# A change to a kernel

A Trainium2 kernel in raw Bass for eight cores. Each change is traced through the code before it is run; then its result is given, and at the end why.

## The inputs

From the reference program:

~~~python
D_MODEL = 1024
BATCH = 8
SEQ = 2048
DEPTH = 4
DEC_BATCH = 128
DEC_SEQ = 1
PAST_LEN = 16384
PAGE_SIZE = 128
CONV_WIDTH = D_MODEL // 2
CONV_HEADS = 8
CONV_K = 3
SSM_WIDTH = D_MODEL // 2
SSM_GROUP = 16
SSM_GROUPS = SSM_WIDTH // SSM_GROUP
SSM_STATE = 64
_FF_RAW = (8 * D_MODEL + 2) // 3
D_FF = ((_FF_RAW + 255) // 256) * 256
N_IN = 3 * CONV_WIDTH + SSM_WIDTH + 2 * D_MODEL
RMS_EPS = 1e-6
DT_MIN = 1e-3
DT_MAX = 1e-1
kernel_name = "gated_conv_s5_hybrid_step"
def setup_inputs(seed: int = 0) -> dict:
    key = jax.random.key(seed)
    ks = jax.random.split(key, 32)
    f32 = jnp.float32
    nrm = lambda k, s, sc: jax.random.normal(k, s, f32) * sc
    lam_im_base = jnp.pi * jnp.arange(SSM_STATE, dtype=f32)
    return {
        "x_prompt": nrm(ks[0], (BATCH, SEQ, D_MODEL), 1.0),
        "x_sample": nrm(ks[1], (DEC_BATCH, DEC_SEQ, D_MODEL), 1.0),
        "state_conv": nrm(ks[2], (DEPTH, DEC_BATCH, CONV_K - 1, CONV_WIDTH), 1.0),
        "state_ssm_re": nrm(ks[3], (DEPTH, DEC_BATCH, SSM_GROUPS, SSM_STATE), 0.5),
        "state_ssm_im": nrm(ks[4], (DEPTH, DEC_BATCH, SSM_GROUPS, SSM_STATE), 0.5),
        "norm1_g": 1.0 + nrm(ks[5], (DEPTH, D_MODEL), 0.02),
        "w_in": nrm(ks[6], (DEPTH, D_MODEL, N_IN), D_MODEL ** -0.5),
        "conv_w": nrm(ks[7], (DEPTH, CONV_K, CONV_WIDTH), CONV_K ** -0.5),
        "conv_b": nrm(ks[8], (DEPTH, CONV_WIDTH), 0.01),
        "ssm_lam_re": -0.5 + nrm(ks[9], (DEPTH, SSM_GROUPS, SSM_STATE), 0.01),
        "ssm_lam_im": lam_im_base + nrm(ks[10], (DEPTH, SSM_GROUPS, SSM_STATE), 0.01),
        "ssm_log_dt": jax.random.uniform(ks[11], (DEPTH, SSM_GROUPS), f32,
                                         math.log(DT_MIN), math.log(DT_MAX)),
        "ssm_b_re": nrm(ks[12], (DEPTH, SSM_GROUPS, SSM_STATE, SSM_GROUP), (2 * SSM_GROUP) ** -0.5),
        "ssm_b_im": nrm(ks[13], (DEPTH, SSM_GROUPS, SSM_STATE, SSM_GROUP), (2 * SSM_GROUP) ** -0.5),
        "ssm_c_re": nrm(ks[14], (DEPTH, SSM_GROUPS, SSM_GROUP, SSM_STATE), SSM_STATE ** -0.5),
        "ssm_c_im": nrm(ks[15], (DEPTH, SSM_GROUPS, SSM_GROUP, SSM_STATE), SSM_STATE ** -0.5),
        "ssm_d": nrm(ks[16], (DEPTH, SSM_WIDTH), 1.0),
        "w_glu": nrm(ks[17], (DEPTH, SSM_WIDTH, SSM_WIDTH), SSM_WIDTH ** -0.5),
        "b_glu": nrm(ks[18], (DEPTH, SSM_WIDTH), 0.01),
        "w_branch": nrm(ks[19], (DEPTH, CONV_WIDTH + SSM_WIDTH, D_MODEL), (D_MODEL // 2) ** -0.5),
        "w_out": nrm(ks[20], (DEPTH, D_MODEL, D_MODEL), (2 * DEPTH * D_MODEL) ** -0.5),
        "norm2_g": 1.0 + nrm(ks[21], (DEPTH, D_MODEL), 0.02),
        "w_gate_up": nrm(ks[22], (DEPTH, D_MODEL, 2 * D_FF), D_MODEL ** -0.5),
        "w_down": nrm(ks[23], (DEPTH, D_FF, D_MODEL), (2 * DEPTH * D_FF) ** -0.5),
        "final_g": 1.0 + nrm(ks[24], (D_MODEL,), 0.02),
    }
~~~

## The kernel

This version passes the check below. Parts that the changes do not touch are left out, as marked.

~~~python
import math
from contextlib import ExitStack
import numpy as np
import concourse.bass as bass
import concourse.mybir as mybir
from concourse.bass_utils import run_bass_kernel_spmd
F32 = mybir.dt.float32
BF16 = mybir.dt.bfloat16
ALU = mybir.AluOpType
AF = mybir.ActivationFunctionType
D = 1024
DEPTH = 4
NS = 16
# ... lines 14 to 16 left out
NCOL = 1040
# ... lines 18 to 22 left out
NIT = 2 * DEPTH
FFN_PASSES = ((0, 12), (12, 10))
BLOCKS = ([(0, 512), (512, 512)], [(0, 384), (384, 384), (768, 256 + NS)])
NSLOT = 5
NSCR = 8
YA, YS, UT = 0, 4, 8
MT = [4, 5, 6, 7, 12, 13, 14, 15]
def unit_table():
    u = []
    def win(tag, *c):
# ... lines 33 to 50 stand in the diff
        for t in range(t0, t0 + nt):
            u.append(("fgu", "w_gate_up", 0, 8, [(128 * t, 128), (DFF + 128 * t, 128)]))
        for j in range(8):
            u.append(("fd", "w_down", t0, nt, [(128 * j, 128)]))
    return u
UNITS = unit_table()
NU = len(UNITS)
ULEN = [kt * sum(n for _, n in cols) for (_, _, _, kt, cols) in UNITS]
UOFF = [sum(ULEN[:i]) for i in range(NU)]
WLEN = sum(ULEN)
# ... lines 61 to 67 stand in the diff
    def mark(self, kind, *key, by=1):
        self.n[kind] = self.n.get(kind, 0) + by
        self.at[(kind,) + key] = self.n[kind]
        return self.sems[kind], by
class Waits:
    def __init__(self, eng, counts, counting):
        self.eng, self.counts, self.counting, self.seen = eng, counts, counting, {}
    def wait_ge(self, kind, *key):
        if self.counting:
            return
        v = self.counts.at[(kind,) + key]
        if self.seen.get(kind, 0) < v:
            self.seen[kind] = v
            self.eng.wait_ge(self.counts.sems[kind], v)
class Counting:
    def then_inc(self, sem, by):
        return self
    def wait_ge(self, sem, v):
        return self
    def matmul(self, *a, **k):
        return self
# ... lines 89 to 98 left out
    def tensor_copy(self, *a, **k):
        return self
# ... lines 101 to 110 left out
def build():
    nc = bass.Bass("TRN2", target_bir_lowering=False, dynamic_dma_scratch_size=4096)
    def din(name, shape):
        return nc.dram_tensor(name, list(shape), F32, kind="ExternalInput").ap()
    def dout(name, shape):
        return nc.dram_tensor(name, list(shape), F32, kind="ExternalOutput").ap()
# ... lines 117 to 132 left out
    chd = nc.dram_tensor("chd", [5, DEPTH, 4, 2, 2, 4, 64], F32, kind="Internal").ap()
    es = ExitStack()
    def sb(name, shape, dt=F32):
        return es.enter_context(nc.sbuf_tensor(name, list(shape), dt))
    X = sb("X", [128, 8, NCOL])
    H = sb("H", [128, 8, NCOL], BF16)
    R = sb("R", [128, 16, NCOL], BF16)
# ... lines 140 to 144 left out
    HBF = sb("HBF", [128, 2, 2, 4, 129], BF16)
    V = sb("V", [128, 16, 2, 128], BF16)
    VS = sb("VS", [128, 16, NS], BF16)
    WBF = sb("WBF", [128, 2, 2, 16, 128], BF16)
    CAF = sb("CAF", [128, 2, 16, 9, 32], BF16)
    KF = sb("KF", [128, 16, 256], BF16)
    BXB = sb("BXB", [128, 2, 16, 32], BF16)
# ... lines 152 to 156 left out
    IDF = sb("IDF", [128, 128])
    ID32 = sb("ID32", [128, 32])
    ONESB = sb("ONESB", [128, 128], BF16)
# ... lines 160 to 162 left out
    SSTB = sb("SSTB", [128, 2, 16, NS], BF16)
    SNEW = sb("SNEW", [128, 2, 16, NS])
    SCV = sb("SCV", [128, 2, 4, NS])
    CINS = sb("CINS", [128, 4, NS])
    PS = es.enter_context(nc.psum_tensor("ps", [128, 8, 512], F32))
    CH = R[:, 0:2, :].rearrange("p a b -> p (a b)").bitcast(F32)[:, 0:640].rearrange("p (z c) -> p z c", z=10)
# ... lines 169 to 175 left out
    mark = counts.mark
    state = {"counting": True}
    BANK = {}
    SLOT = {}
    UNIT_END = {}
    def bc(ap, dims, off=0):
        return bass.AP(ap.tensor, ap.offset + off, [list(ap.ap[0])] + [list(x) for x in dims])
# ... lines 183 to 189 left out
    def has_s(it):
        return it // DEPTH == SAMPLE_HALF
    def x_loaded(W, half, b, c0, n, kt):
        W.wait_ge(f"lx{b}{kt // 4}", half)
        if c0 + n > 1024:
            W.wait_ge("lxs", half)
# ... lines 196 to 215 left out
    def tensor(e):
        W = Waits(e, counts, state["counting"])
        rel = {}
        st = {"u": 0, "banks": list(range(8)), "i": 0}
        def take(b):
            if b in rel:
                W.wait_ge(*rel[b])
            return b
        def ring():
            st["i"] = (st["i"] + 1) % len(st["banks"])
            return take(st["banks"][st["i"]])
        def unit(tag):
            i = st["u"]
            ui = i % NU
            assert UNITS[ui][0] == tag, (tag, UNITS[ui])
            st["u"] = i + 1
            slot = i % NSLOT
            W.wait_ge(f"w{slot}", i)
            kt = UNITS[ui][3]
            return i, RING[:, slot, 0:ULEN[ui]].rearrange("p (k c) -> p k c", k=kt), kt
        def proj(w, mt, src, kts, c0, n, emptied, *key):
            b = ring()
            BANK[key] = b
            for i, (kw, ks) in enumerate(kts):
                ins = e.matmul(PS[:, b, 0:n], lhsT=w[1][:, kw, mt * 128:(mt + 1) * 128], rhs=src[:, ks, c0:c0 + n],
                               start=i == 0, stop=i == len(kts) - 1)
            ins.then_inc(*mark("proj", *key))
            rel[b] = emptied
            UNIT_END[w[0]] = ("proj",) + key
        def by_row(outs, n_id, b, c0, n, banks, mid=None):
            for bk in banks:
                take(bk)
            for k in range(8):
# ... lines 249 to 251 left out
                for (w, mt, key, emptied), bk in zip(outs, banks):
                    ins = e.matmul(PS[:, bk, 0:n], lhsT=w[1][:, k, mt * 128:(mt + 1) * 128], rhs=H[:, k, c0:c0 + n],
                                   start=k == 0, stop=k == 7)
                    if k == 7:
                        ins.then_inc(*mark("proj", *key))
# ... lines 257 to 259 left out
        def sums(n_id, b, c0, n, bk=None):
            bk = ring() if bk is None else take(bk)
            BANK["sum", n_id, b] = bk
            for kt in range(8):
                W.wait_ge("sq", n_id, b, kt)
                ins = e.matmul(PS[:, bk, 0:n], lhsT=ONESB[:], rhs=H[:, kt, c0:c0 + n], start=kt == 0, stop=kt == 7)
            ins.then_inc(*mark("sum", n_id, b))
            rel[bk] = ("rstd", n_id, b, 0)
        def kf_taps(it, r):
            bk = take(7)
            W.wait_ge("caf", it, 7, 1)
            W.wait_ge("bxb", it, 1)
            for i in range(2):
                q = 2 * r + i
                for ri in range(2):
                    for s4 in range(4):
                        ins = e.matmul(PS[32 * s4:32 * s4 + 32, bk, 256 * i + 32 * s4:256 * i + 256], lhsT=BXB[:, ri, q, :],
                                       rhs=CAF[:, ri, q, 0:8 - s4, :], start=i == 0 and ri == 0, stop=ri == 1,
                                       tile_position=(0, 32 * s4), skip_group_check=True)
            ins.then_inc(*mark("kfp", it, r))
            rel[bk] = ("kfd", it, r)
        H8 = [(k, k) for k in range(8)]
        def state_in(it, f):
            for bk in (0, 1):
# ... lines 284 to 290 stand in the diff
                    for hs in range(2):
                        c = 256 * (rg % 2) + 128 * ri
                        ins = e.matmul(PS[:, rg // 2, c:c + 128], lhsT=WBF[:, hs, ri, q, :], rhs=V[:, q, hs, :],
                                       start=rg % 2 == 0 and ri == 0 and hs == 0, stop=hs == 1, skip_group_check=True)
            ins.then_inc(*mark("ssm", it, f, "b"))
            for bk in (0, 1):
                rel[bk] = ("scan", it, f, "v2")
        def state_out(it, f):
            hb = f % 2
            for bk in (2, 3):
                take(bk)
            W.wait_ge("kfd", it, 7)
            for rg in range(4):
                q = 4 * f + rg
                c = 256 * (rg % 2)
                e.matmul(PS[:, 2 + rg // 2, c:c + 256], lhsT=KF[:, q, 0:128], rhs=V[:, q, :, :], start=rg % 2 == 0, stop=False, skip_group_check=True)
                e.matmul(PS[:, 2 + rg // 2, c + 128:c + 256], lhsT=KF[:, q, 128:256], rhs=V[:, q, 0, :], start=False, stop=False, skip_group_check=True)
            W.wait_ge("caf", it, 8, 1)
            W.wait_ge("hbf", it, f, 1)
            for rg in range(4):
                q = 4 * f + rg
                for hj in range(2):
                    for ri in range(2):
                        c = 256 * (rg % 2) + 128 * hj
                        ins = e.matmul(PS[:, 2 + rg // 2, c:c + 128], lhsT=CAF[:, ri, q, 4 * hj + 1:4 * hj + 5, :], rhs=HBF[:, hb, ri, rg, 0:128],
# ... lines 316 to 322 stand in the diff
            W.wait_ge("vs", it, 3)
            for q in range(16):
                for ri in range(2):
                    ins = e.matmul(PS[:, 0, 256 * ri + NS * q:256 * ri + NS * q + NS], lhsT=WBF[:, 1, ri, q, :], rhs=VS[:, q, :],
                                   start=q == 0 and ri == 0, stop=True, skip_group_check=True)
            ins.then_inc(*mark("ssm", it, "sb"))
            rel[0] = ("snew", it)
            for q in range(16):
                e.matmul(PS[:, 2, NS * q:NS * q + NS], lhsT=KF[:, q, 0:128], rhs=VS[:, q, :], start=q == 0, stop=False, skip_group_check=True)
            W.wait_ge("sstb", it)
            for q in range(16):
                for ri in range(2):
                    ins = e.matmul(PS[96:128, 2, NS * q:NS * q + NS], lhsT=CAF[:, ri, q, 1, :], rhs=SSTB[:, ri, q, :],
                                   start=False, stop=ri == 1, tile_position=(0, 96), skip_group_check=True)
            ins.then_inc(*mark("ssm", it, "sy"))
            rel[2] = ("ys", it, "s", 3)
        def conv_in(it, w, f, b, c0, n):
            W.wait_ge("h", 2 * it, b, 7)
            proj(w, 0, H, H8, c0, n, ("cin", it, f, b), it, "c", f, b)
            proj(w, 1, H, H8, c0, n, ("vcp", it, f, b), it, "v", f, b)
        def gates(it, w, j, b, c0, n):
            proj(w, 0, H, H8, c0, n, ("gate", it, j, b, 0), it, "ga", j, b)
            proj(w, 1, H, H8, c0, n, ("gate", it, j, b, 1), it, "gs", j, b)
        def tail(it, what, ws, kts, n_id):
            blks = blocks(it)
            for b, (c0, n) in enumerate(blks):
                for i, j in enumerate(TAILJ):
                    if i == 2 and b:
                        sums(n_id, b - 1, *blks[b - 1])
                    w, mt = ws[i]
                    last_in = ("m", it, 7, b) if what == "wo" else ("g", it, FFN_PASSES[1][0] + FFN_PASSES[1][1] - 1, b)
                    W.wait_ge(*last_in)
# ... lines 355 to 360 stand in the diff
            for b, (c0, n) in enumerate(blks):
                by_row([(wz[f // 2], f % 2, (it, "u", f, b), ("ut", it, f, b)) for f in range(4)], 2 * it, b, c0, n, (4, 5, 6, 7),
                       first_sums if b == 0 else None)
# ... lines 364 to 410 stand in the diff
                    proj(wbr, j % 2, R, [(4 + k, UT + k) for k in range(4)], c0, n, ("m", it, j, b, "b"), it, "ob", j, b)
        def wout(it):
            blks = blocks(it)
            kts = [(k, MT[k]) for k in range(8)]
            for jh in range(2):
                w = unit("wo")
                for b, (c0, n) in enumerate(blks):
                    W.wait_ge("m", it, 7, b)
                    for mt in range(2):
                        proj(w, mt, R, kts, c0, n, ("x", it, "wo", 2 * jh + mt, b), it, "wo", 2 * jh + mt, b)
            ws = [unit("wo"), unit("wo")]
            tail(it, "wo", [(ws[0], 0), (ws[0], 1), (ws[1], 0), (ws[1], 1)], kts, 2 * it + 1)
        def ffn(it):
            blks = blocks(it)
            nb = len(blks)
# ... lines 426 to 458 left out
        def parameters():
            for z in range(10):
                bk = 5 + z // 4
# ... lines 462 to 464 left out
                ins = e.matmul(PS[0:64, bk, 128 * (z % 4):128 * (z % 4) + 128], lhsT=CH[:, z, :], rhs=IDF[:], start=True, stop=True)
                rel[bk] = ("pv", "tp")
            ins.then_inc(*mark("par"))
        W.wait_ge("msk")
        st["banks"] = list(range(4))
        for b, (c0, n) in enumerate(blocks(0)):
# ... lines 471 to 473 left out
        for it in range(NIT):
            blks = blocks(it)
            nb = len(blks)
# ... lines 477 to 488 left out
    def scalar(e):
        W = Waits(e, counts, state["counting"])
        rel = {}
        def act(out, in_, func, **kw):
            return e.activation(out=out, in_=in_, func=func, **kw)
        def slot(i, emptied, *key):
            if i in rel:
                W.wait_ge(*rel[i])
            rel[i] = emptied
            SLOT[key] = i
            return i
        def norm(it, which, n_id, b, c0, n):
            W.wait_ge("msk")
            act(EPSC[:, 2:3], EPSC[:, 0:1], AF.Ln)
            half, l = half_of(it)
# ... lines 504 to 518 left out
            act(SCR[:, i, 0:n], PS[:, BANK["sum", n_id, b], 0:n], AF.Ln, bias=EPSC[:, 0:1], scale=1.0 / D).then_inc(*mark("rstd", n_id, b, 0))
            W.wait_ge("rstd", n_id, b, 0)
            act(SCR[:, i, 0:n], SCR[:, i, 0:n], AF.Exp, scale=-0.5).then_inc(*mark("rstd", n_id, b, 1))
        def tables(it):
# ... lines 523 to 526 left out
            for f in range(4):
                for hs in (1, 0):
                    for g2 in range(2):
                        yield ("cm", it, "w", f, hs)
                        W.wait_ge("cm", it, "w", f, hs)
                        act(WBF[:, hs, :, 4 * f:4 * f + 4, 64 * g2:64 * g2 + 64], w[1 - hs].rearrange("p z (q x) -> p z q x", q=4), AF.Copy,
                            scale=MG2[:, g2:g2 + 1]).then_inc(*mark("wbf", it, f, hs, g2))
# ... lines 534 to 538 left out
            for m in range(9):
                src = stc if m == 0 else w[m % 2]
                for g2 in range(2):
# ... lines 542 to 544 left out
                    act(CAF[h, :, :, m, 16 * g2:16 * g2 + 16], v4(src)[h], AF.Copy).then_inc(*mark("caf", it, m, g2))
        def kf_taps(it, r):
            W.wait_ge("kfp", it, r)
            act(KF[:, 2 * r:2 * r + 2, 128:256], PS[:, 7, :].rearrange("p (q c) -> p q c", q=2)[:, :, 128:256], AF.Copy).then_inc(*mark("kfa", it, r, 3))
            for s4 in range(3):
                h = slice(32 * s4, 32 * s4 + 32)
                act(KF[h, 2 * r:2 * r + 2, 32 * s4 + 32:128], PS[h, 7, :].rearrange("p (q c) -> p q c", q=2)[:, :, 32 * s4 + 32:128],
                    AF.Copy).then_inc(*mark("kfa", it, r, s4))
        def mixer(it):
            half, l = half_of(it)
            blks = blocks(it)
            nb = len(blks)
# ... lines 557 to 559 left out
            def v_copy(f, b, c0, n):
                i = slot(b, ("cin", it, f, b), it, "v", f, b)
                W.wait_ge("proj", it, "v", f, b)
                act(SCR[:, i, 0:n], PS[:, BANK[it, "v", f, b], 0:n], AF.Copy).then_inc(*mark("vcp", it, f, b))
            def taps_begin(f):
                i = 4 + 2 * (f % 2)
                slot(i, ("ya", it, f, nb - 1), it, "acc", f)
                slot(i + 1, ("ya", it, f, nb - 1), it, "acc+", f)
                acc = bass.AP(SCR[:].tensor, SCR[:, i, :].offset, [list(SCR[:].ap[0]), [1, NCOL]])
                ncol = 1040 if has_s(it) else 1024
                for b in range(nb):
                    W.wait_ge("cin", it, f, b)
# ... lines 572 to 588 stand in the diff
                    act(at, PS[:, BANK[it, name, j, b], 0:n], AF.Sigmoid).then_inc(*mark("gate", it, j, b, g))
            for b, (c0, n) in enumerate(blks):
                for f in range(4):
                    W.wait_ge("proj", it, "u", f, b)
                    act(R[:, UT + f, c0:c0 + n], PS[:, BANK[it, "u", f, b], 0:n], AF.Copy).then_inc(*mark("ut", it, f, b))
                v_copy(0, b, c0, n)
            if it == 0:
                for _ in tables(0):
                    pass
# ... lines 598 to 630 stand in the diff
            st = {"k": 0, "step": 0}
            g = tables(it + 1) if it + 1 < NIT else None
            nxt = next(g) if g is not None else None
            def step():
                nonlocal nxt
                st["step"] += 1
                for _ in range(2):
                    if nxt is not None and STEP.get(nxt, 999) < st["step"] - 1:
                        nxt = next(g, None)
            def silu(t, b, c0, n):
                i = slot(st["k"] % 5 + 3, ("g", it, t, b), it, "silu", t, b)
                st["k"] += 1
                W.wait_ge("proj", it, "g", t, b)
                act(SCR[:, i, 0:n], PS[:, BANK[it, "g", t, b], 0:n], AF.Silu).then_inc(*mark("silu", it, t, b))
# ... lines 645 to 664 left out
        def parameters():
# ... lines 666 to 668 left out
            W.wait_ge("msk")
# ... lines 670 to 677 left out
        for b, (c0, n) in enumerate(blocks(0)):
            norm(0, "n1", 0, b, c0, n)
        for it in range(NIT):
# ... lines 681 to 693 left out
    def vector(e):
        W = Waits(e, counts, state["counting"])
        st = {"v": 0}
        def tt(out, a, b, op):
            return e.tensor_tensor(out=out, in0=a, in1=b, op=op)
# ... lines 699 to 705 left out
        def norm(it, which, n_id, b, c0, n, kts=range(8)):
            half, l = half_of(it)
# ... lines 708 to 710 left out
            for kt in kts:
# ... lines 712 to 714 left out
                dst = X if which == "fg" else H
                m = mark("fgx", it, b, kt) if which == "fg" else mark("h", n_id, b, kt)
                stt(dst[:, kt, c0:c0 + n], X[:, kt, c0:c0 + n], pcol(name[0], name[1] + kt), SCR[:, i, 0:n], ALU.mult, ALU.mult).then_inc(*m)
        def add_x(it, what, j, b, c0, n):
# ... lines 719 to 724 left out
            tt(X[:, j, c0:c0 + n], X[:, j, c0:c0 + n], PS[:, BANK[it, what, j, b], 0:n], ALU.add).then_inc(*mark("x", it, what, j, b))
        def tables(it):
# ... lines 727 to 832 left out
            tt(PRS[:, 3, :].rearrange("p (q c) -> p q c", q=16), bc(ID32[:, 0:1], [[0, 16], [1, 32]]), bc(PT[:, r0:r0 + 1], [[1, 16], [0, 32]]),
               ALU.mult).then_inc(*mark("dd", it))
        def kf_skip(it, r):
            W.wait_ge("dd", it)
            W.wait_ge("kfa", it, r, 2)
            for s4 in range(4):
                h = slice(32 * s4, 32 * s4 + 32)
                m = mark("kfd", it, r) if s4 == 3 else own()
                tt(KF[h, 2 * r:2 * r + 2, 32 * s4:32 * s4 + 32], PS[h, 7, :].rearrange("p (q c) -> p q c", q=2)[:, :, 32 * s4:32 * s4 + 32],
                   PRS[h, 3, :].rearrange("p (q c) -> p q c", q=16)[:, 2 * r:2 * r + 2, :], ALU.add).then_inc(*m)
        def mixer(it):
            half, l = half_of(it)
            blks = blocks(it)
            nb = len(blks)
            sample = has_s(it)
            def cin(f):
                if f:
                    W.wait_ge("tap", it, f - 1)
                elif it:
                    W.wait_ge("tap", it - 1, 3)
                for b, (c0, n) in enumerate(blks):
                    cin1(f, b, c0, n)
            def cin1(f, b, c0, n):
                W.wait_ge("proj", it, "c", f, b)
                W.wait_ge("vcp", it, f, b)
                if f:
                    W.wait_ge("acc", it, f - 1)
                elif it:
                    W.wait_ge("acc", it - 1, 3)
                tt(CIN[:, 256 + c0:256 + c0 + n], PS[:, BANK[it, "c", f, b], 0:n], SCR[:, SLOT[it, "v", f, b], 0:n], ALU.mult).then_inc(*mark("cin", it, f, b))
            def taps(f):
# ... lines 864 to 867 left out
                W.wait_ge("cin", it, f, nb - 1)
# ... lines 869 to 875 left out
                if sample:
# ... lines 877 to 879 left out
                    e.tensor_copy(CINS[:, f, :], CIN[:, 1280:1296]).then_inc(*mark("tap", it, f, "s"))
# ... lines 881 to 884 left out
                stt(acc[:, 0:1024], CIN[:, 0:1024], w0, acc[:, 0:1024], ALU.mult, ALU.add).then_inc(*mark("tap", it, f))
            def ya(f):
                acc = bass.AP(SCR[:].tensor, SCR[:, SLOT[it, "acc", f], :].offset, [list(SCR[:].ap[0]), [1, NCOL]])
                done()
                W.wait_ge("tap", it, f)
                for b, (c0, n) in enumerate(blks):
                    W.wait_ge("proj", it, "zb", f, b)
                    tt(R[:, YA + f, c0:c0 + n], acc[:, c0:c0 + n], PS[:, BANK[it, "zb", f, b], 0:n], ALU.mult).then_inc(*mark("ya", it, f, b))
            def scan(f):
# ... lines 894 to 903 left out
                W.wait_ge("ssm", it, f, "b")
# ... lines 905 to 913 left out
            def scan_rest(f):
# ... lines 915 to 920 left out
                if f > 1:
                    W.wait_ge("ssm", it, f - 2, "y", 1)
                e.tensor_copy(HBF[:, hb, :, :, 0:1], HC[:, l, :, qs].rearrange("p r (q o) -> p r q o", o=1)).then_inc(*own())
                W.wait_ge("scan", it, f, "g1")
                for ri in range(2):
                    for q in range(4):
                        e.tensor_tensor_scan(
                            out=GS[:, ri, q, :], data0=bc(AB[:, 6, 16 * l + 4 * f + q:16 * l + 4 * f + q + 1], [[0, 128]]), data1=GS[:, ri, q, :],
                            initial=HC[:, l, ri, 4 * f + q:4 * f + q + 1], op0=ALU.mult, op1=ALU.add).then_inc(*own())
# ... lines 930 to 941 left out
            def sample_ssm():
                ar = bc(AB[:, 0, 16 * l:16 * l + 16], [[1, 16], [0, NS]])
                ai = bc(AB[:, 1, 16 * l:16 * l + 16], [[1, 16], [0, NS]])
                t1 = PRS[:, 0, 0:256].rearrange("p (q t) -> p q t", t=NS)
                t2 = PRS[:, 0, 256:512].rearrange("p (q t) -> p q t", t=NS)
                W.wait_ge("sst", l)
                W.wait_ge("scan", it, 3, "end")
                if l:
                    W.wait_ge("ssn", it - 1)
                for ri in range(2):
                    tt(t1, SST[:, ri], ar, ALU.mult).then_inc(*own())
                    tt(t2, SST[:, 1 - ri], ai, ALU.mult).then_inc(*own())
                    done()
                    tt(SNEW[:, ri], t1, t2, ALU.subtract if ri == 0 else ALU.add).then_inc(*own())
                    done()
                W.wait_ge("ssm", it, "sb")
# ... lines 958 to 987 stand in the diff
                W.wait_ge("proj", it, "oa", j, b)
                tt(ga, ga, PS[:, BANK[it, "oa", j, b], 0:n], ALU.mult).then_inc(*mark("m", it, j, b, "a"))
                W.wait_ge("proj", it, "ob", j, b)
# ... lines 991 to 998 stand in the diff
                    pass
# ... lines 1000 to 1019 stand in the diff
                    tt(R[:, UT + mo, c0:c0 + n], R[:, YS + mo, c0:c0 + n], SCR[:, SLOT[it, "sig", b, mo], 0:n], ALU.mult).then_inc(*mark("utg", it, b, mo))
            for j in range(8):
                for b, (c0, n) in enumerate(blks):
                    merge(j, b, c0, n)
        def tail(it, what, which, n_it, n_id):
            blks = blocks(it)
            nb = len(blks)
# ... lines 1027 to 1040 left out
        def ffn(it):
            blks = blocks(it)
            nb = len(blks)
# ... lines 1044 to 1050 left out
            def glu(t, t0, b, c0, n):
# ... lines 1052 to 1054 left out
                tt(R[:, t - t0, c0:c0 + n], SCR[:, i, 0:n], PS[:, BANK[it, "up", t, b], 0:n], ALU.mult).then_inc(*mark("g", it, t, b))
            for pi, (t0, nt) in enumerate(FFN_PASSES):
                k0 = 0
                if pi == 0:
# ... lines 1059 to 1062 left out
                for t in range(t0 + k0, t0 + nt):
                    for b, (c0, n) in enumerate(blks):
                        glu(t, t0, b, c0, n)
                        step()
                if pi == 1 and g is not None:
                    for _ in g:
# ... lines 1069 to 1079 stand in the diff
                return v[:, 64 * z:64 * z + 64]
            lr, li, ld = col(0), col(1), col(2)
            dt, a, th, e1, x1, x2, c0, s0, c1, s1, den, nr, u1, u2 = (col(z) for z in range(3, 17))
            def one(out, p, q, op):
                done()
                tt(out, p, q, op).then_inc(*own())
# ... lines 1086 to 1144 left out
            e.tensor_copy(TP[:, 0:8, :], PS[0:64, 5:7, :].rearrange("p b (z c) -> p (b z) c", z=4)).then_inc(*own())
            e.tensor_copy(TP[:, 8:10, :], PS[0:64, 7, 0:256].rearrange("p (z c) -> p z c", z=2)).then_inc(*mark("pv", "tp"))
        W.wait_ge("msk")
# ... lines 1148 to 1151 left out
        for b, (c0, n) in enumerate(blocks(0)):
            norm(0, "n1", 0, b, c0, n)
        for it in range(NIT):
# ... lines 1155 to 1170 left out
    def gpsimd(e):
        W = Waits(e, counts, state["counting"])
        def load_unit(i):
            slot, ui, l = i % NSLOT, i % NU, i // NU % DEPTH
            if i >= NSLOT:
                W.wait_ge(*UNIT_END.get(i - NSLOT, ("proj", 0)))
            e.dma_start(out=RING[:, slot, 0:ULEN[ui]], in_=wseq[l, :, UOFF[ui]:UOFF[ui] + ULEN[ui]]).then_inc(*mark(f"w{slot}", i, by=16))
# ... lines 1178 to 1180 left out
        e.memset(IDF[:], 0.0).then_inc(*mark("msk", "id"))
        W.wait_ge("msk", "id")
        e.affine_select(out=IDF[:], in_=IDF[:], pattern=[[-1, 128]], compare_op=ALU.not_equal, fill=1.0, base=0, channel_multiplier=1).then_inc(*mark("msk", "aff"))
# ... lines 1184 to 1190 left out
        e.memset(KF[:], 0.0).then_inc(*mark("msk"))
        for i in range(NSLOT, NIT * NU):
            load_unit(i)
    def sync(e):
        W = Waits(e, counts, state["counting"])
        def load_x(half, b, c0, n):
            n_ = min(n, 1024 - c0)
            for kh in range(2):
                e.dma_start(out=X[:, 4 * kh:4 * kh + 4, c0:c0 + n_], in_=xp[half, :, 4 * kh:4 * kh + 4, c0:c0 + n_]).then_inc(*mark(f"lx{b}{kh}", half, by=16))
            if n_ < n:
                e.dma_start(out=X[:, :, 1024:1040], in_=xs[:, :, :]).then_inc(*mark("lxs", half, by=16))
        def prep_loads(it):
# ... lines 1203 to 1212 left out
            for f in range(4):
# ... lines 1214 to 1218 left out
                for s4 in range(4):
                    e.dma_start(out=PRS[32 * s4:32 * s4 + 32, 0, :], in_=bc4(chd, 4 * 16384 + o, [[512, 2], [0, 16], [1, 512]])).then_inc(*mark("pa4", it, f, by=16))
                if f:
                    W.wait_ge("wbf", it, f - 1, 0, 1)
                for s4 in range(4):
                    e.dma_start(out=PRS[32 * s4:32 * s4 + 32, 2, :], in_=bc4(chd, (3 - s4) * 16384 + o, [[512, 2], [0, 16], [1, 512]])).then_inc(*mark("pw", it, f, by=16))
        def bc4(t, off, dims):
            return bass.AP(t.tensor, t.offset + off, [list(x) for x in dims])
        def sample_in(it):
            l = it % DEPTH
            if l:
                W.wait_ge("snew", it - 1)
                W.wait_ge("sstb", it - 1)
                W.wait_ge("tap", it - 1, 3)
                W.wait_ge("scs0", it - 1)
            e.dma_start(out=SST[:], in_=sst_in[l]).then_inc(*mark("sst", l, by=16))
            e.dma_start(out=SCV[:], in_=scv_in[l]).then_inc(*mark("scv", l, by=16))
            W.wait_ge("scv", l)
            e.dma_start(out=sconv_o[l, :, 0], in_=SCV[:, 1]).then_inc(*mark("scs0", it, by=16))
        def sample_out(it):
            l = it % DEPTH
            W.wait_ge("tap", it, 3, "s")
            e.dma_start(out=sconv_o[l, :, 1], in_=CINS[:]).then_inc(*mark("scs1", it, by=16))
            W.wait_ge("snew", it)
            e.dma_start(out=ssn_o[l], in_=SNEW[:]).then_inc(*mark("ssn", it, by=16))
        e.dma_start(out=AB[:, 4:7, :], in_=lam_in[:, :, :]).then_inc(*mark("lam", by=16))
        e.dma_start(out=PT[:], in_=pt_in[:, :]).then_inc(*mark("pt", by=16))
        for b, (c0, n) in enumerate(blocks(0)):
            load_x(0, b, c0, n)
        W.wait_ge("pv", "tp")
        for z in range(10):
            m, ri = z // 2, z % 2
            for g2 in range(2):
                dst = bc4(chd, m * 16384 + ri * 256 + g2 * 512, [[1024, 16], [64, 4], [1, 64]])
                e.dma_start(out=dst, in_=TP[:, z, 64 * g2:64 * g2 + 64]).then_inc(*mark("chd", 0, by=16))
        prep_loads(0)
        for it in range(NIT):
            half, l = half_of(it)
# ... lines 1257 to 1285 left out
    for _ in range(2):
# ... lines 1287 to 1356 left out
~~~

## The check

Each version is built for the chip and then run in the instruction-level simulator with its race detector on. The run must end, and the outputs must be finite and agree with the reference within bounds. A version can fail by a data race, a semaphore race, a deadlock, NaN or inf, wrong values, a read of memory that it has not written, or a refusal by the build. The simulator fills memory that was never written with NaN and refuses most reads of bytes that still belong to an earlier tile.

## Change 1, to the kernel above

~~~diff
--- before.py
+++ after.py
@@ -33,18 +33,18 @@
         u.append((tag, "w_in", 0, 8, list(c)))
     for f0 in range(2):
         win("zu", (1536 + 256 * f0, 256))
-    for f0 in range(2):
-        win("cv", (512 + 256 * f0, 128), (1024 + 256 * f0, 128))
-        win("zb", (256 * f0, 256))
-        win("cv", (640 + 256 * f0, 128), (1152 + 256 * f0, 128))
-    for j in range(2):
+    for f in range(4):
+        win("cv", (512 + 128 * f, 128), (1024 + 128 * f, 128))
+        if f % 2 == 0:
+            win("zb", (128 * f, 256))
+    for j in range(3):
         win("gg", (2048 + 128 * j, 128), (3072 + 128 * j, 128))
     u.append(("glu", "w_glu", 0, 4, [(0, 512)]))
     for j in range(8):
-        if j < 6:
-            win("gg", (2048 + 128 * (j + 2), 128), (3072 + 128 * (j + 2), 128))
         if j % 2 == 0:
             u.append(("wb", "w_branch", 0, 8, [(128 * j, 256)]))
+        if j < 5:
+            win("gg", (2048 + 128 * (j + 3), 128), (3072 + 128 * (j + 3), 128))
     for jh in range(4):
         u.append(("wo", "w_out", 0, 8, [(256 * jh, 256)]))
     for (t0, nt) in FFN_PASSES:
@@ -61,7 +61,7 @@
 KINDS = ("proj", "ssm", "sum", "kfp", "par",
          "ut", "vcp", "acc", "ys", "gate", "sig", "silu", "sq", "rstd", "wbf", "bxb", "caf", "kfa", "sstb", "pex",
          "v", "cin", "tap", "ya", "h", "x", "utg", "m", "g", "hbf", "scan", "tw", "cm", "kfd", "fgx", "snew", "pv",
-         "msk", "vu", "vs", "ysc", "dd")
+         "msk", "vu", "vs", "dd")
 class Counts:
     def __init__(self, sems):
         self.sems, self.at, self.n = sems, {}, {}
@@ -284,7 +284,7 @@
                 take(bk)
             for hs in range(2):
                 W.wait_ge("wbf", it, 3, hs, 1)
-            W.wait_ge("vu", it, 15)
+            W.wait_ge("vu", it, 7, 3)
             for rg in range(4):
                 q = 4 * f + rg
                 for ri in range(2):
@@ -316,7 +316,7 @@
                                        start=False, stop=ri == 1, skip_group_check=True)
                 if rg % 2:
                     ins.then_inc(*mark("ssm", it, f, "y", rg // 2))
-                    rel[2 + rg // 2] = ("ys", it, f, rg // 2)
+                    rel[2 + rg // 2] = ("ys", it, f, rg, 3)
         def sample_ssm(it):
             for bk in (0, 2):
                 take(bk)
@@ -355,6 +355,7 @@
                     proj(w, mt, R, kts, c0, n, ("x", it, what, j, b), it, what, j, b)
         def mixer(it, first_sums):
             blks = blocks(it)
+            nb = len(blks)
             wz = [unit("zu"), unit("zu")]
             wc = unit("cv")
             st["banks"] = [0, 1, 2, 3]
@@ -364,47 +365,52 @@
                 conv_in(it, wc, 0, b, c0, n)
             st["banks"] = [4, 5, 6, 7]
             wb_ = None
-            if it == 0:
-                for r in range(8):
-                    kf_taps(0, r)
             for f in range(4):
-                state_in(it, f)
                 if f % 2 == 0:
                     wb_ = unit("zb")
-                if f:
-                    wc = unit("cv") if f % 2 else wc2
-                    for b, (c0, n) in enumerate(blks):
-                        conv_in(it, wc, f, b, c0, n)
-                    state_out(it, f - 1)
-                if f % 2:
-                    wc2 = unit("cv") if f == 1 else None
                 for b, (c0, n) in enumerate(blks):
                     proj(wb_, f % 2, H, H8, c0, n, ("ya", it, f, b), it, "zb", f, b)
-            if has_s(it):
-                sample_ssm(it)
-            for j in range(2):
-                wg = unit("gg")
-                for b, (c0, n) in enumerate(blks):
-                    gates(it, wg, j, b, c0, n)
-                if j == 0:
+                if f < 3:
+                    wc = unit("cv")
+                    for b, (c0, n) in enumerate(blks):
+                        conv_in(it, wc, f + 1, b, c0, n)
+                if it == 0 and f == 0:
+                    for r in range(8):
+                        kf_taps(0, r)
+                state_in(it, f)
+                if f == 1 or f == 2:
+                    state_out(it, f - 1)
+            ahead = [(j, b) for j in range(3) for b in range(nb)][:6 if nb == 2 else 7]
+            wg = None
+            for i, (j, b) in enumerate(ahead):
+                if b == 0:
+                    wg = unit("gg")
+                gates(it, wg, j, b, *blks[b])
+                if i == nb - 1:
+                    state_out(it, 2)
+                    if has_s(it):
+                        sample_ssm(it)
+                if i == 2 * nb - 1:
                     state_out(it, 3)
             st["banks"] = list(range(8))
             w = unit("glu")
-            W.wait_ge("ysc", it, 3, 15)
+            W.wait_ge("ys", it, 3, 3, 3)
             if has_s(it):
                 W.wait_ge("ys", it, "s", 3)
             for b, (c0, n) in enumerate(blks):
                 for mo in range(4):
                     proj(w, mo, R, [(k, YS + k) for k in range(4)], c0, n, ("sig", it, b, mo), it, "glu", b, mo)
             wbr = None
+            rest = [(j, b) for j in range(8) for b in range(nb)][len(ahead):]
             for j in range(8):
-                if j < 6:
-                    wg = unit("gg")
                 if j % 2 == 0:
                     wbr = unit("wb")
                 for b, (c0, n) in enumerate(blks):
-                    if j < 6:
-                        gates(it, wg, j + 2, b, c0, n)
+                    if rest:
+                        gj, gb = rest.pop(0)
+                        if gb == 0:
+                            wg = unit("gg")
+                        gates(it, wg, gj, gb, *blks[gb])
                     W.wait_ge("ya", it, 3, b)
                     proj(wbr, j % 2, R, [(k, YA + k) for k in range(4)], c0, n, ("m", it, j, b, "a"), it, "oa", j, b)
                     W.wait_ge("utg", it, b, 3)
@@ -572,17 +578,15 @@
                 act(acc[:, 0:ncol], CIN[:, 256:256 + ncol], AF.Identity, scale=pcol("cw", l * 12 + 8 + f),
                     bias=pcol("cb", l * 4 + f)).then_inc(*mark("acc", it, f))
             def gelu(f):
-                W.wait_ge("vu", it, 15)
-                if has_s(it):
-                    W.wait_ge("vs", it, 3)
-                for bi in range(2):
-                    W.wait_ge("ssm", it, f, "y", bi)
-                    act(R[:, UT + f, 512 * bi:512 * bi + 512], PS[:, 2 + bi, :], AF.Gelu).then_inc(*mark("ys", it, f, bi))
+                for rg in range(4):
+                    W.wait_ge("ssm", it, f, "y", rg // 2)
+                    for s4 in range(4):
+                        src = PS[32 * s4:32 * s4 + 32, 2 + rg // 2, 256 * (rg % 2):256 * (rg % 2) + 256].rearrange("p (h k) -> p h k", h=2)
+                        dst = bc(R[32 * rg:32 * rg + 32, YS + f, 128 * s4:128 * s4 + 1], [[512, 2], [1, 128]])
+                        act(dst, src, AF.Gelu).then_inc(*mark("ys", it, f, rg, s4))
             def gate(j, b, c0, n):
                 if j == 0:
                     W.wait_ge("ssm", it, 3, "b")
-                    if has_s(it):
-                        W.wait_ge("ssm", it, "sb")
                 for (name, (kind, i, at), g) in zip(("ga", "gs"), gate_at(it, j, b, n), range(2)):
                     slot((kind, i) if kind == "wbg" else i, ("m", it, j, b), it, name, j, b)
                     W.wait_ge("proj", it, name, j, b)
@@ -598,33 +602,33 @@
                 for r in range(8):
                     kf_taps(0, r)
             for f in range(4):
+                taps_begin(f)
+                if f < 3:
+                    for b, (c0, n) in enumerate(blks):
+                        v_copy(f + 1, b, c0, n)
                 if f:
-                    for b, (c0, n) in enumerate(blks):
-                        v_copy(f, b, c0, n)
-                taps_begin(f)
-                if f:
-                    gelu(f - 1)
-            if has_s(it):
-                W.wait_ge("ssm", it, "sy")
-                for rg in range(4):
-                    act(R[32 * rg:32 * rg + 32, YS:YS + 4, 1024:1024 + NS],
-                        PS[96:128, 2, 0:16 * NS].rearrange("p (f r t) -> p r f t", f=4, r=4)[:, rg], AF.Gelu).then_inc(*mark("ys", it, "s", rg))
-            for b, (c0, n) in enumerate(blks):
-                gate(0, b, c0, n)
-            gelu(3)
-            for b, (c0, n) in enumerate(blks):
-                gate(1, b, c0, n)
-            free = list(range(8)) if half == 0 else list(range(2, 8))
+                    gelu(f - 1) if f < 3 else None
+            ahead = [(j, b) for j in range(3) for b in range(nb)][:6 if nb == 2 else 7]
+            for i, (j, b) in enumerate(ahead):
+                gate(j, b, *blks[b])
+                if i == nb - 1:
+                    gelu(2)
+                    if has_s(it):
+                        W.wait_ge("ssm", it, "sy")
+                        for rg in range(4):
+                            act(R[32 * rg:32 * rg + 32, YS:YS + 4, 1024:1024 + NS],
+                                PS[96:128, 2, 0:16 * NS].rearrange("p (f r t) -> p r f t", f=4, r=4)[:, rg], AF.Gelu).then_inc(*mark("ys", it, "s", rg))
+                if i == 2 * nb - 1:
+                    gelu(3)
             k = 0
             for b, (c0, n) in enumerate(blks):
                 for mo in range(4):
-                    i = slot(free[k % len(free)], ("utg", it, b, mo), it, "sig", b, mo)
+                    i = slot(4 + k % 4, ("utg", it, b, mo), it, "sig", b, mo)
                     k += 1
                     W.wait_ge("proj", it, "glu", b, mo)
                     act(SCR[:, i, 0:n], PS[:, BANK[it, "glu", b, mo], 0:n], AF.Sigmoid, bias=pcol("bg", l * 4 + mo), scale=1.0).then_inc(*mark("sig", it, b, mo))
-            for j in range(2, 8):
-                for b, (c0, n) in enumerate(blks):
-                    gate(j, b, c0, n)
+            for j, b in [(j, b) for j in range(8) for b in range(nb)][len(ahead):]:
+                gate(j, b, *blks[b])
         def ffn(it):
             blks = blocks(it)
             nb = len(blks)
@@ -958,30 +962,19 @@
                 for ri in range(2):
                     tt(SNEW[:, ri], SNEW[:, ri], PS[:, 0, 256 * ri:256 * ri + 256].rearrange("p (q t) -> p q t", t=NS),
                        ALU.add).then_inc(*(mark("snew", it) if ri else own()))
-            def spread():
-                for b in range(nb):
-                    W.wait_ge("ut", it, 3, b)
-                if it:
+            def spread(b, c0, n):
+                W.wait_ge("ut", it, 3, b)
+                if it and b == 0:
                     W.wait_ge("ssm", it - 1, 3, "y", 1)
-                k = 0
-                for rg in range(4):
-                    for s4 in range(4):
-                        src = bc(R[32 * rg:32 * rg + 32, UT, 128 * s4:128 * s4 + 1], [[NCOL, 4], [512, 2], [1, 128]])
-                        e.tensor_copy(V[32 * s4:32 * s4 + 32].rearrange("p (f r) h k -> p r f h k", f=4)[:, rg], src).then_inc(*mark("vu", it, k))
-                        k += 1
-                if sample:
+                for c in range(c0 // 128, min(c0 + n, 1024) // 128):
+                    hs, s4 = c // 4, c % 4
+                    for rg in range(4):
+                        e.tensor_copy(V[32 * s4:32 * s4 + 32].rearrange("p (f r) h k -> p r f h k", f=4)[:, rg, :, hs],
+                                      R[32 * rg:32 * rg + 32, UT:UT + 4, 128 * c:128 * c + 128]).then_inc(*mark("vu", it, c, rg))
+                if c0 + n > 1024:
                     for rg in range(4):
                         e.tensor_copy(VS[96:128].rearrange("p (f r) t -> p r f t", f=4)[:, rg],
                                       R[32 * rg:32 * rg + 32, UT:UT + 4, 1024:1024 + NS]).then_inc(*mark("vs", it, rg))
-            def gather(f):
-                W.wait_ge("ys", it, f, 1)
-                k = 0
-                for rg in range(4):
-                    for s4 in range(4):
-                        src = R[32 * s4:32 * s4 + 32, UT + f, 256 * rg:256 * rg + 256].rearrange("p (h k) -> p h k", h=2)
-                        dst = bc(R[32 * rg:32 * rg + 32, YS + f, 128 * s4:128 * s4 + 1], [[512, 2], [1, 128]])
-                        e.tensor_copy(dst, src).then_inc(*mark("ysc", it, f, k))
-                        k += 1
             def merge(j, b, c0, n):
                 (_, _, ga), (_, _, gs) = gate_at(it, j, b, n)
                 W.wait_ge("gate", it, j, b, 1)
@@ -991,8 +984,14 @@
                 tt(gs, gs, PS[:, BANK[it, "ob", j, b], 0:n], ALU.mult).then_inc(*mark("m", it, j, b, "b"))
                 W.wait_ge("m", it, j, b, "b")
                 tt(R[:, MT[j], c0:c0 + n], ga, gs, ALU.add).then_inc(*mark("m", it, j, b))
-            cin(0)
-            spread()
+            if it:
+                W.wait_ge("tap", it - 1, 3)
+            for b, (c0, n) in enumerate(blks):
+                spread(b, c0, n)
+                cin1(0, b, c0, n)
+            taps(0)
+            ya(0)
+            cin(1)
             if it == 0:
                 st["step"] = 0
                 for _ in tables(0):
@@ -1000,20 +999,18 @@
                 for r in range(8):
                     kf_skip(0, r)
             for f in range(4):
-                if f:
-                    cin(f)
                 scan(f)
-                taps(f)
-                ya(f)
-                if f:
-                    gather(f - 1)
+                if f < 3:
+                    taps(f + 1)
+                    ya(f + 1)
                 scan_rest(f)
+                if f < 2:
+                    cin(f + 2)
             if sample:
                 sample_ssm()
-            gather(3)
             for b, (c0, n) in enumerate(blks):
                 for mo in range(4):
-                    W.wait_ge("ysc", it, mo, 15)
+                    W.wait_ge("ys", it, mo, 3, 3)
                     if c0 + n > 1024:
                         W.wait_ge("ys", it, "s", 3)
                     W.wait_ge("sig", it, b, mo)
@@ -1069,11 +1066,11 @@
                         pass
                 for j in range(8 if pi == 0 else 4):
                     for b, (c0, n) in enumerate(blks):
+                        if pi == 1 and nb * j + b < 8 and it + 1 < NIT:
+                            kf_skip(it + 1, nb * j + b)
                         add_x(it, f"fd{pi}", j, b, c0, n)
                         if pi == 0:
                             step()
-                        elif nb * j + b < 8 and it + 1 < NIT:
-                            kf_skip(it + 1, nb * j + b)
         def parameters():
             v = PRS[:].rearrange("p a b -> p (a b)")
             def col(z):
~~~

### Trace

1. The hunks, in order.
 - Unit table: order of "gg" and "wb" units.
 - KINDS: "ysc" dropped.
 - `state_in`: waits `("vu", it, 7, 3)`.
 - `state_out`: `rel` of banks 2 and 3 becomes `("ys", it, f, rg, 3)`.
 - Tensor `mixer`: order of zb, conv_in, kf_taps, state_in, state_out; a list `ahead` of gates; sample_ssm after the j=0 gates; the later gates come from `rest`.
 - Scalar `gelu`: 16 activations from banks 2/3 into R tiles YS. `gate`: the wait on `("ssm", it, "sb")` removed.
 - Scalar `mixer`: taps_begin first, then v_copy of f+1; gates ahead; sig slots `4 + k % 4`.
 - Vector `spread`: per block; `gather` removed.
 - Vector `mixer`: spread and cin1(0) per block, then taps(0), ya(0), cin(1), and only then tables(0).
 - Vector ffn: kf_skip moved ahead of add_x.

2. Unit order. Is the table consumed in the same order?
 - Table: zu, zu, cv0, zb, cv1, cv2, zb, cv3, gg0..2, glu, then wb, gg3, gg4, wb, gg5, gg6, wb, gg7.
 - Tensor code: zu, zu, cv. Then f=0 takes zb, cv; f=1 takes cv; f=2 takes zb, cv; f=3 takes none. This matches.
 - For nb=2, `ahead` is 6 pairs, so gg0..gg2. The rest are 10 pairs. j=0: wb, gg3 at b=0. j=1: gg4. j=2: wb, gg5. j=3: gg6. j=4: wb, gg7. The table for j=0..4 reads wb, gg3, gg4, wb, gg5, gg6, wb, gg7. It matches.
 - For nb=3, 7 pairs take gg0..gg2, with (2,0) last. The rest start (2,1), (2,2), (3,0), so gg3 is taken inside j=0 after wb. At j=1 the pops are (3,1), (3,2), (4,0), which takes gg4. It stays in step.

3. `gelu`. Is the rearranged write legal and correct?
 - The old path put R[32*s4, UT+f, 256*rg + ...] into R[32*rg, YS+f, 128*s4 + 512h + k]. The old gelu column 512*bi + c equals 256*rg + ... with rg = 2*bi + ..., so the new source `PS[32*s4.., 2 + rg//2, 256*(rg%2)..]` is the same data.
 - All partition starts are multiples of 32. The output is bf16 in SBUF, so the PSUM write-dtype rule is not involved.
 - Old readers of tiles 4..7 are matmuls that precede the ssm matmuls on TensorE, and the Trainium skill (PSUM page) states that matmuls start and complete in program order. This closes.

4. `spread` per chunk. For c=0..7, `hs, s4 = c // 4, c % 4`, and the source columns are 128*c = 512*hs + 128*s4, as before.
 - Blocks of 384, 384 and 272 columns give chunks 0-2, 3-5 and 6-7, since min(1040, 1024)//128 = 8.
 - The last mark is (7, 3), the key in `state_in`. The sample part is marked "vs". Closed.

5. Scalar `gate` without the "sb" wait. `sample_ssm` on TensorE reads `WBF[:, 1, ri, q, :]`, and it now follows the j=0 gates.
 - Does a j=0 gate write into WBF? The kept wait on `("ssm", it, 3, "b")` and the kind "wbg" suggest so, but the body of `gate_at` is left out.
 - Six fp32 tiles of up to 384 columns (9216 B) would exceed one hs half (8192 B) if packed from the start. This stays a possible race in the second half, at it=4 or later.

6. Vector order at it=0. Vector issues `spread(b)` and `cin1(0, b)` for both blocks, then `taps(0)`, `ya(0)`, `cin(1)`, and after that `if it == 0: ... tables(0)` and `kf_skip(0, r)`.
 - What must be complete before `cin(1)` passes? In `cin1` with f=1: `W.wait_ge("vcp", it, 1, b)` and `if f: W.wait_ge("acc", it, f - 1)`, so acc(0, 0).
 - acc(0, 0) is incremented only by the activation in scalar `taps_begin(0)`. `taps(0)` also works on acc in place, but the start of that function is left out, so `cin1` is the printed proof.

7. Scalar order at it=0. The stream is: the "ut" copies and `v_copy(0, b)`; then `if it == 0: for _ in tables(0): pass`; then `for r in range(8): kf_taps(0, r)`; then `for f in range(4): taps_begin(f)`.
 - The scalar queue is strict FIFO, so acc(0, 0) comes after all eight kf_taps.
 - Scalar `tables(0)` contains `W.wait_ge("cm", it, "w", f, hs)`. The marks of "cm" lie in left-out lines, presumably vector's own tables.
 - To avoid resting on them, `kf_taps` is followed next.

8. The kf chain, from printed lines.
 - Scalar `kf_taps(0, 1)` waits `("kfp", 0, 1)`.
 - TensorE `kf_taps(0, 1)` begins `bk = take(7)`. After r=0, `rel[bk] = ("kfd", it, r)` makes that a wait on kfd(0, 0).
 - kfd(0, 0) is marked in vector `kf_skip(0, 0)` at s4 == 3, the only mark of it.
 - Vector `kf_skip(0, 0)` is issued after `cin(1)`, which waits for acc(0, 0).
 - acc(0, 0) is after scalar `kf_taps(0, 7)`, which is after `kf_taps(0, 1)`.
 - The cycle is: vector cin(1) → scalar taps_begin(0) → scalar kf_taps(0, 1) → TensorE kf_taps(0, 1) → vector kf_skip(0, 0) → vector cin(1).

9. Can anything break it?
 - Could `seen` suppress the acc wait? For it=0 this is the first requirement on "acc" that is certain, and its value is 1. Either it waits here, or `taps(0)` already waited for the same value at an even earlier place. Both block.
 - Could the generator on vector have run earlier? The only printed call for layer 0 is this one; ffn uses `tables(it + 1)`. kf_skip(0, r) is likewise called only here.
 - The old order was `cin(0)`, `spread()`, tables, kf_skip, and only then taps(0). Vector then needed only vcp(0) before its tables, and scalar issues that before its own tables. The change moved taps(0), ya(0) and cin(1) ahead on vector, while scalar still has tables and kf_taps ahead of taps_begin(0).

10. TensorE is caught as well. Before kf_taps it now issues zb(0) and conv_in(1) over banks 4..7. In half 0, the two zb projections and the first c and v use the four banks; the fifth projection retakes the bank of zb(0, 0), whose `rel` is ya(0, 0). Vector `ya(0)` waits tap(0, 0), which is in turn built from acc(0, 0). So kf_taps is not even reached on TensorE. The same knot closes from another side.

11. Remaining places. The sig slots 4..7 go through `slot`, which waits on the slot's earlier user. kf_skip before add_x keeps its printed waits on "dd" and "kfa". Sample bank 2 is guarded by ("ys", it, 2, 1, 3), which scalar issues before its wait on "sy". No further fault shows there.

12. Weighing. The cycle in steps 6 to 8 sits in the first mixer, depends on no timing, and stops three engines before any output is made. The possible WBF overwrite of step 5 comes iterations later and rests partly on left-out lines, so it is never reached. The forecast is a deadlock at it=0.

Verdict before the run: it deadlocks (chance of passing: 3 in 100).

### Result

The version deadlocked.

~~~text
DeadlockException: Deadlock detected!
simulate(): machine quiescent with 5 timeline(s) still parked — deadlock:
  Core 0: DVE waits for ACT, ACT waits for DVE.
  Core 0: DVE is stuck at I-30487 (EventSemaphore, just before kernel.py:704): s_acc (Sem107) is 0 and must be >= 1. ACT I-25438 (Activation, kernel.py:499) would add 1, but comes 96 instructions after I-25342, where ACT is stuck; 31 more instructions would add to it.
  Core 0: ACT is stuck at I-25342 (EventSemaphore, just before kernel.py:499): s_cm (Sem132) is 0 and must be >= 1. DVE I-30582 (TensorTensor, kernel.py:702) would add 1, but comes 95 instructions after I-30487, where DVE is stuck; 143 more instructions would add to it.
  Core 0: PL is stuck at I-38712 (EventSemaphore, just before kernel.py:1174): s_proj (Sem100) is 16 and must be >= 20. PE I-255 (Matmult, kernel.py:240) would add 1, but comes 8 instructions after I-247, where PE is stuck; 2383 more instructions would add to it.
  Core 0: PE is stuck at I-247 (EventSemaphore, just before kernel.py:240): s_ya (Sem123) is 0 and must be >= 1. DVE I-30493 (TensorTensor, kernel.py:702) would add 1, but comes 6 instructions after I-30487, where DVE is stuck; 79 more instructions would add to it.
  Core 0: SP is stuck at I-39683 (EventSemaphore, just before kernel.py:1214): s_tw (Sem131) is 0 and must be >= 1. DVE I-30573 (TensorTensor, kernel.py:702) would add 1, but comes 86 instructions after I-30487, where DVE is stuck; 7 more instructions would add to it.
~~~

## Trying a fix

Steps 6, 7 and 10 found it: DVE waits for `s_acc`, 0 of 1; ACT for `s_cm`, 0 of 1; PE for `s_ya`. Vector's `tables(0)` and TensorE's `kf_taps` must come first. Step 5's likely WBF race needs `sample_ssm` before the gates, with the "sb" wait restored.

~~~diff
--- before.py
+++ after.py
@@ -366,4 +366,7 @@
             st["banks"] = [4, 5, 6, 7]
             wb_ = None
+            if it == 0:
+                for r in range(8):
+                    kf_taps(0, r)
             for f in range(4):
                 if f % 2 == 0:
@@ -375,7 +378,4 @@
                     for b, (c0, n) in enumerate(blks):
                         conv_in(it, wc, f + 1, b, c0, n)
-                if it == 0 and f == 0:
-                    for r in range(8):
-                        kf_taps(0, r)
                 state_in(it, f)
                 if f == 1 or f == 2:
@@ -383,4 +383,6 @@
             ahead = [(j, b) for j in range(3) for b in range(nb)][:6 if nb == 2 else 7]
             wg = None
+            if has_s(it):
+                sample_ssm(it)
             for i, (j, b) in enumerate(ahead):
                 if b == 0:
@@ -389,6 +391,4 @@
                 if i == nb - 1:
                     state_out(it, 2)
-                    if has_s(it):
-                        sample_ssm(it)
                 if i == 2 * nb - 1:
                     state_out(it, 3)
@@ -588,4 +588,6 @@
                 if j == 0:
                     W.wait_ge("ssm", it, 3, "b")
+                    if has_s(it):
+                        W.wait_ge("ssm", it, "sb")
                 for (name, (kind, i, at), g) in zip(("ga", "gs"), gate_at(it, j, b, n), range(2)):
                     slot((kind, i) if kind == "wbg" else i, ("m", it, j, b), it, name, j, b)
@@ -610,13 +612,13 @@
                     gelu(f - 1) if f < 3 else None
             ahead = [(j, b) for j in range(3) for b in range(nb)][:6 if nb == 2 else 7]
+            if has_s(it):
+                W.wait_ge("ssm", it, "sy")
+                for rg in range(4):
+                    act(R[32 * rg:32 * rg + 32, YS:YS + 4, 1024:1024 + NS],
+                        PS[96:128, 2, 0:16 * NS].rearrange("p (f r t) -> p r f t", f=4, r=4)[:, rg], AF.Gelu).then_inc(*mark("ys", it, "s", rg))
             for i, (j, b) in enumerate(ahead):
                 gate(j, b, *blks[b])
                 if i == nb - 1:
                     gelu(2)
-                    if has_s(it):
-                        W.wait_ge("ssm", it, "sy")
-                        for rg in range(4):
-                            act(R[32 * rg:32 * rg + 32, YS:YS + 4, 1024:1024 + NS],
-                                PS[96:128, 2, 0:16 * NS].rearrange("p (f r t) -> p r f t", f=4, r=4)[:, rg], AF.Gelu).then_inc(*mark("ys", it, "s", rg))
                 if i == 2 * nb - 1:
                     gelu(3)
@@ -990,7 +992,4 @@
                 spread(b, c0, n)
                 cin1(0, b, c0, n)
-            taps(0)
-            ya(0)
-            cin(1)
             if it == 0:
                 st["step"] = 0
@@ -999,4 +998,7 @@
                 for r in range(8):
                     kf_skip(0, r)
+            taps(0)
+            ya(0)
+            cin(1)
             for f in range(4):
                 scan(f)
~~~

At it=0 vector, scalar and TensorE now all finish the tables and kf work before anything that needs acc(0, 0). The sample outputs leave bank 2 before `state_out(it, 2)` takes it, and scalar empties them in that order, so no new cycle shows. The remaining risk is a fault hidden by the deadlock, in the left-out lines of `gate_at`, `scan`, or the ffn around `kf_skip`. A pass is likelier than not. Chance of passing: 70 in 100.

The patched version passed the check.

The run bears out the s_acc and s_cm cycle: with vector's setup and TensorE's `kf_taps` first, the check passes (not run on a chip). That cures the fault, giving up at it=0 the early `taps(0)`, `ya(0)` and `cin(1)` on vector and the early zb and f=1 projections on TensorE. "must come first" is too strong: by the printed waits, issuing `taps_begin(0)` and the f=1 `v_copy` ahead of scalar's tables would also break the cycle (the bodies of the tables are largely left out). The WBF race guesses at `gate_at`; its sample reordering, untested alone, may be unneeded order.

## Why change 1 failed

The deciding rule, shown by code and message, is that two in-order queues which each wait on a later increment of the other both stop. Before the change, scalar also issued `tables(0)` and its `kf_taps` ahead of `taps_begin(0)`. What protected the kernel from the cycle of vector and scalar was vector's order: `tables(0)` and `kf_skip(0, r)` came before `taps(0)`. A chip would hang too: the Trainium skill's page on hangs lists an unsatisfiable set of semaphore waits as a cause (not run).

The trace in hindsight. Steps 6, 7 and 9 decided it. The cycle met is shorter than the one in step 8. "vector cin(1)" is not the stop: vector stands before `ya(0)`, which precedes `cin(1)`. Scalar stands in `tables(0)`, so its `kf_taps` is not reached; step 7 saw that wait but left it as presumption. Step 10 is confirmed: 8 + 4 + 4 gives s_proj 16, then s_ya.
Step 3, "Old readers of tiles 4..7 are matmuls": vector's "utg" product reads YS too. Step 9, "needed only vcp(0)": also "proj" and "ut". Step 12, "stops three engines": five timelines parked. Step 5 guessed at the unprinted `gate_at`; the patched version restores the "sb" wait and moves the sample work, so its pass leaves that race open.

To carry over. When work is moved ahead of a setup phase on one engine, list each increment it now waits for and check that the producing engine issues it before its own share of that setup, where that share waits on the first engine, directly or through another engine.
